# A change to a kernel

A Trainium2 kernel in raw Bass. Each change is traced through the code before it is run; then its result is given, and at the end why.

## The inputs

From the reference program:

~~~python
D_MODEL = 1024
BATCH = 1
SEQ = 256
DEPTH = 2
PLE_DIM = 256
D_FF = 2816
EPS = 1e-6
Q_BLOCK = 128
A_HEADS = 8
A_HEAD_DIM = 64
MOBA_BLOCK = 256
MOBA_TOPK = 3
MOBA_Q_CHUNK = 16
B_HEADS = 8
MLA_Q_RANK = 256
MLA_KV_RANK = 128
MLA_NOPE = 64
MLA_ROPE = 32
MLA_V = 64
ROPE_THETA = 10000.0
T5_BUCKETS = 32
T5_MAX_DIST = 128
C_HEADS = 16
C_HEAD_DIM = 64
A_WIDTH = A_HEADS * A_HEAD_DIM
B_WIDTH = B_HEADS * MLA_V
AB_IN = 3 * A_WIDTH + MLA_Q_RANK + MLA_KV_RANK + MLA_ROPE
AB_OUT = A_WIDTH + B_WIDTH
C_WIDTH = C_HEADS * C_HEAD_DIM
C_IN = 3 * C_WIDTH + C_HEADS
N_EVEN = (DEPTH + 1) // 2
N_ODD = DEPTH // 2
kernel_name = 'hybrid_moba_mla_fox_macaron'
F32 = jnp.float32
_drawn_inputs = setup_inputs
def setup_inputs(seed: int = 0) -> dict:
    key = jax.random.key(seed)
    ks = iter(jax.random.split(key, 32))
    def w(shape, fan_in):
        return jax.random.normal(next(ks), shape, F32) * fan_in ** -0.5
    def gain(shape):
        return 1.0 + 0.02 * jax.random.normal(next(ks), shape, F32)
    return {
        'x': jax.random.normal(next(ks), (BATCH, SEQ, D_MODEL), F32),
        'p': jax.random.normal(next(ks), (DEPTH, BATCH, SEQ, PLE_DIM), F32),
        't5_bias': 0.5 * jax.random.normal(next(ks), (T5_BUCKETS, A_HEADS), F32),
        'ff1_norm': gain((DEPTH, D_MODEL)),
        'ff1_w_in': w((DEPTH, D_MODEL, 2 * D_FF), D_MODEL),
        'ff1_w_out': w((DEPTH, D_FF, D_MODEL), D_FF),
        'mix_norm': gain((DEPTH, D_MODEL)),
        'ff2_norm': gain((DEPTH, D_MODEL)),
        'ff2_w_in': w((DEPTH, D_MODEL, 2 * D_FF), D_MODEL),
        'ff2_w_out': w((DEPTH, D_FF, D_MODEL), D_FF),
        'ple_norm': gain((DEPTH, D_MODEL)),
        'ple_w_gate': w((DEPTH, D_MODEL, D_MODEL), D_MODEL),
        'ple_w_proj': w((DEPTH, PLE_DIM, D_MODEL), PLE_DIM),
        'ab_w_in': w((N_EVEN, D_MODEL, AB_IN), D_MODEL),
        'mla_q_norm': gain((N_EVEN, MLA_Q_RANK)),
        'mla_w_uq': w((N_EVEN, MLA_Q_RANK, B_HEADS * (MLA_NOPE + MLA_ROPE)), MLA_Q_RANK),
        'mla_kv_norm': gain((N_EVEN, MLA_KV_RANK)),
        'mla_w_ukv': w((N_EVEN, MLA_KV_RANK, B_HEADS * (MLA_NOPE + MLA_V)), MLA_KV_RANK),
        'ab_w_out': w((N_EVEN, AB_OUT, D_MODEL), AB_OUT),
        'fox_w_in': w((N_ODD, D_MODEL, C_IN), D_MODEL),
        'fox_b_f': 3.0 + 0.5 * jax.random.normal(next(ks), (N_ODD, C_HEADS), F32),
        'fox_w_out': w((N_ODD, C_WIDTH, D_MODEL), C_WIDTH),
        'final_norm': gain((D_MODEL,)),
    }
def setup_inputs(seed=0):
    import zlib
    import numpy as np
    out = dict(_drawn_inputs(seed))
    spreads = {}
    factors = {'ff1_norm': 5.525,
     'mix_norm': 5.899,
     'ff2_norm': 5.978,
     'ple_norm': 8.0,
     'mla_q_norm': 8.0,
     'mla_kv_norm': 8.0,
     'final_norm': 2.828}
    for name, (base, spread) in spreads.items():
        noise = np.random.default_rng([zlib.crc32(name.encode()), seed]).standard_normal(out[name].shape)
        drawn = base * np.exp(spread * noise) if base else spread * noise
        out[name] = jnp.asarray(drawn.astype(out[name].dtype))
    for name, factor in factors.items():
        out[name] = (out[name] * factor).astype(out[name].dtype)
    return out
~~~

## The kernel

This version passes the check below. Parts that the changes do not touch are left out, as marked.

~~~python
import concourse.bass as bass
from concourse import mybir
from concourse.alu_op_type import AluOpType as ALU
from contextlib import ExitStack
P = 128
T = 2
SEQ = T * P
D = 1024
KD = D // P
FF = 2816
PAIRS = FF // 256
LAYERS = 2
RING = 3
UNIT = 2048
HALF = UNIT // 2
EPS = 1e-6
A_HEADS, A_DIM = 8, 64
B_HEADS, NOPE, ROPE, VDIM = 8, 64, 32, 64
Q_RANK, KV_RANK = 256, 128
QK_B = NOPE + ROPE
C_HEADS, C_DIM = 16, 64
AUG = 2
MLA_C = Q_RANK + KV_RANK + ROPE
HEADS = 16
BIG = 3.0e38
FFN_UNITS = 3 * PAIRS
AB1 = D
AB2 = 3 * A_HEADS * A_DIM + MLA_C - D
WIDTHS = []
START = {}
def _lay_out_units():
    def phase(name, widths):
        START[name] = len(WIDTHS)
        WIDTHS.extend(widths)
    for layer in range(LAYERS):
# ... lines 36 to 52 left out
N_UNITS = len(WIDTHS)
def program(nc, x_in, p_in, t5_bias, ff1_norm, ff1_w_in, ff1_w_out, mix_norm, ff2_norm, ff2_w_in,
# ... lines 55 to 58 left out
    ACT = mybir.ActivationFunctionType
    AX = mybir.AxisListType
    ctx = ExitStack()
    with ctx:
        def sb(name, shape, dt=f32):
            return ctx.enter_context(nc.sbuf_tensor(name, shape, dt))
        def sem(name):
            return ctx.enter_context(nc.semaphore(name))
# ... lines 67 to 70 left out
        xg = sb("xg", [P, T, D])
# ... lines 72 to 80 left out
        rstd = sb("rstd", [P, T])
# ... lines 82 to 113 left out
        ident = sb("ident", [P, P])
# ... lines 115 to 122 left out
        t5_dram = nc.dram_tensor("t5_scratch", [A_HEADS, P, 512], f32, kind="Internal")
        bank = [ctx.enter_context(nc.psum_tensor(f"bank{i}", [P, 512], f32)) for i in range(8)]
        GATE, UP = bank[4], bank[5]
# ... lines 126 to 137 left out
        x_ready = sem("x_ready")
        meansq_ready = sem("meansq_ready")
        rstd_ready = sem("rstd_ready")
# ... lines 141 to 145 left out
        xg_ready = sem("xg_ready")
# ... lines 147 to 155 left out
        gated = sem("gated")
# ... lines 157 to 176 left out
        staged = sem("staged")
        qkT_done = sem("qkT_done")
        qkT_copied = sem("qkT_copied")
        logits_done = sem("logits_done")
        biased = sem("biased")
        max_done = sem("max_done")
        exp_done = sem("exp_done")
        probsT_done = sem("probsT_done")
        probsT_copied = sem("probsT_copied")
        inv_done = sem("inv_done")
        pv_done = sem("pv_done")
        head_done = sem("head_done")
        out_stored = sem("out_stored")
        def Y0(t):
            return [bank[2 * t][:, :], bank[2 * t + 1][:, :]]
        def Z0(t):
            return [bank[4 + 2 * t][:, :], bank[5 + 2 * t][:, :]]
        FINAL = 4 * LAYERS
        CONSTS = 10
        F_Z, F_ABS, F_EXP, F_LN, F_LOG = range(5)
        F_STEPS = 4
        ATTENTION_BANKS = ({"T": 4, "S": 6, "P": 2, "O": 0}, {"T": 2, "S": 0, "P": 6, "O": 4})
        PARTS = ((0, 0), (1, 0), (0, 1), (1, 1))
        def parts(b):
            return PARTS if b < FINAL else ((0, 0), (0, 1), (1, 0), (1, 1))
        norm_gain = []
        for layer in range(LAYERS):
            norm_gain += [ff1_norm[layer:layer + 1, :], mix_norm[layer:layer + 1, :],
                          ff2_norm[layer:layer + 1, :], ple_norm[layer:layer + 1, :]]
        norm_gain.append(final_norm.unsqueeze(0))
        def t_index(b):
            layer, k = divmod(b, 4)
            return 5 * layer + (k if k < 2 else k + 1)
        block = ctx.enter_context(nc.Block())
        @block.sync
        def _(sp):
            def load(n, source, i=0):
                if n >= RING:
                    sp.wait_ge(lo_split, 2 * (n - RING + 1) + 2 * RING * i)
                chunks = source.shape[1]
                sp.dma_start(raw[:, n % RING, 0:WIDTHS[n]].rearrange("p (k c) -> p k c", k=chunks),
                             source).then_inc(raw_landed[n % RING], 16)
            def rows(w, k0, nk, c0, width):
                return w[k0 * P:(k0 + nk) * P, c0:c0 + width].rearrange("(k p) c -> p k c", p=P)
            def load_x(c):
                for t in range(T):
                    cols = slice(c * 512, (c + 1) * 512)
                    sp.dma_start(x[:, t, cols], x_in[0, t * P:(t + 1) * P, cols]).then_inc(x_landed[c], 16)
            load_x(0)
            for layer in range(LAYERS):
# ... lines 227 to 231 left out
                    def gate_u(i):
                        return w_in[:, :, bass.ds(i * 256, 256)]
                    def up_u(i):
                        return w_in[:, :, bass.ds(i * 256 + FF, 256)]
                    def down_u(i):
                        return w_out[:, bass.ds(i * 2, 2), :]
# ... lines 238 to 270 left out
                            load(START["fox_q2"] + j, rows(fox_w_in[0], 4 + 2 * j, 2, 0, D))
                        for c, name in enumerate(("fox_k", "fox_v")):
                            for j in range(4):
                                load(START[name] + j, rows(fox_w_in[0], 2 * j, 2, (c + 1) * D, D))
                    if half == 0:
                        w = (ab_w_out, fox_w_out)[layer][0]
                        for j in range(4):
                            load(START["out", layer] + j, rows(w, 2 * j, 2, 0, D))
                for j in range(4):
                    load(START["gate", layer] + j, rows(ple_w_gate[layer], 2 * j, 2, 0, D))
                load(START["proj", layer], rows(ple_w_proj[layer], 0, 2, 0, D))
            for part, (t, c) in enumerate(parts(FINAL)):
                sp.wait_ge(xg_ready, 4 * FINAL + part + 1)
                sp.dma_start(out[0, t * P:(t + 1) * P, c * 512:(c + 1) * 512],
                             xg[:, t, c * 512:(c + 1) * 512]).then_inc(out_stored, 16)
            sp.wait_ge(out_stored, 16 * 4)
        @block.gpsimd
        def _(pool):
            for c, landed in enumerate((half_gain_landed, gain_landed[0])):
                cols = slice(c * 512, (c + 1) * 512)
                pool.dma_start(gain[:, 0, cols], norm_gain[0][:, cols].partition_broadcast(P)).then_inc(landed, 16)
            pool.dma_start(upper[:, :], c_upper).then_inc(upper_landed, 16)
            pool.dma_start(p_sb, p_in.rearrange("l b (t q) c -> q (l b) t c", q=P)).then_inc(const_landed, 16)
            pool.dma_start(t5_sb[:, :], t5_bias).then_inc(const_landed, 16)
            pool.dma_start(onehot, c_onehot).then_inc(const_landed, 16)
# ... lines 296 to 303 left out
            def load_gain(b):
                pool.wait_ge(xg_ready, 4 * (b - 1))
                pool.dma_start(gain[:, b % 2, :], norm_gain[b].partition_broadcast(P)).then_inc(
                    gain_landed[b % 2], 16)
            roots = [0]
            def inverse_root(to, mean, exponent):
                nc.gpsimd.tensor_scalar(mean, mean, EPS, None, ALU.add).then_inc(root_step, 1)
                roots[0] += 1
                pool.wait_ge(root_step, roots[0])
                return nc.gpsimd.tensor_tensor(to, mean, exponent, ALU.pow)
            def rstds(b):
                for t in range(T):
                    pool.wait_ge(meansq_ready, T * b + t + 1)
                    last = inverse_root(rstd[:, t:t + 1], meansq[:, t:t + 1], minus_half[:, 0:1])
                    if b == FINAL:
                        last.then_inc(rstd_ready, 1)
                if b == FINAL:
                    return
                if b % 4 in (1, 3):
                    if b % 4 == 1:
# ... lines 324 to 326 left out
                        last = nc.gpsimd.tensor_scalar(q_rstd[:, :], rstd[:, :], -A_DIM ** -0.5, None, ALU.mult)
                    last.then_inc(rstd_ready, 1)
                else:
                    last.then_inc(root_step, 1)
# ... lines 331 to 335 left out
                    for t in range(T):
                        last = nc.gpsimd.tensor_scalar(diag[:, t, :], ident[:, :], rstd[:, t:t + 1], None, ALU.mult)
                    last.then_inc(rstd_ready, 1)
            def stage_heads(first, start, end, kinds):
                def stage_head(h, s, used):
                    if used is not None:
                        pool.wait_ge(qkT_done, used)
                    for j, (block0, width, column, source) in enumerate(kinds):
                        ins = nc.gpsimd.tensor_copy(stage[:, s, block0:block0 + T, column:column + width],
                                                    source(h))
                    ins.then_inc(staged, 1)
# ... lines 347 to 370 left out
            def rope_op(out_, a, b, op):
                nc.gpsimd.tensor_tensor(out_, a, b, op).then_inc(rope_step, 1)
                steps[0] += 1
            def rotate(x1, x2, co, si, tmp):
                if steps[0]:
                    pool.wait_ge(rope_step, steps[0])
                rope_op(tmp[0], x1, co, ALU.mult)
                rope_op(tmp[1], x2, si, ALU.mult)
                rope_op(tmp[2], x1, si, ALU.mult)
                rope_op(tmp[3], x2, co, ALU.mult)
                pool.wait_ge(rope_step, steps[0])
                rope_op(x1, tmp[0], tmp[1], ALU.subtract)
                rope_op(x2, tmp[2], tmp[3], ALU.add)
# ... lines 384 to 396 left out
            def rotate_q(t):
                wide = [P, B_HEADS, half]
                rotate(q_b[:, t, :, NOPE:NOPE + half], q_b[:, t, :, NOPE + half:QK_B],
                       cos[:, t:t + 1, :].to_broadcast(wide), sin[:, t:t + 1, :].to_broadcast(wide),
                       [rope_t[:, j, :, :] for j in range(4)])
# ... lines 402 to 433 left out
        def _(pe):
            Y = [[bank[0], bank[1]], [bank[2], bank[3]]]
            Z = [[bank[4], bank[5]], [bank[6], bank[7]]]
            ROW = bank[7]
            def product(out_, a_hi, a_lo, b_hi, b_lo, start, stop):
                nc.tensor.matmul(out_, a_hi, b_hi, start=start, stop=False)
                nc.tensor.matmul(out_, a_hi, b_lo, start=False, stop=False)
                return nc.tensor.matmul(out_, a_lo, b_hi, start=False, stop=stop)
# ... lines 442 to 455 left out
            def transpose_part(source, part, banks):
                t, c = PARTS[part]
                for k in range(4):
                    ins = nc.tensor.transpose(banks[t][c][:, k * P:(k + 1) * P],
                                              source[:, t, c * 512 + k * P:c * 512 + (k + 1) * P], ident[:, :])
                ins.then_inc(t_done, 1)
            def closing_unit(n, hi, lo, k0, first, b):
                s, width = n % RING, WIDTHS[n] // 2
                pe.wait_ge(lo_split, 2 * (n + 1))
                for part, (t, c) in enumerate(parts(b)):
                    for k in range(2):
                        c0 = k * width + 512 * c
                        ins = product(Y[t][c][:, :], hi[:, k0 + k, t * P:(t + 1) * P],
                                      lo[:, k0 + k, t * P:(t + 1) * P],
                                      w_hi[:, s, c0:c0 + 512], w_lo[:, s, c0:c0 + 512],
                                      start=first and k == 0, stop=k == 1)
                    ins.then_inc(y_part if part < 3 else unit_used, 1)
                    if part and b < FINAL:
                        pe.wait_ge(xg_ready, 4 * b + part)
                        transpose_part(xg, part - 1, Y)
            def last_part(b):
                pe.wait_ge(xg_ready, 4 * b + 4)
                transpose_part(xg, 3, Y)
            def narrow_unit(n, target, i=0, b=None, chunks=range(KD)):
                s = n % RING
                hi = w_hi[:, s, :].rearrange("p (k c) -> p k c", k=KD)
                lo = w_lo[:, s, :].rearrange("p (k c) -> p k c", k=KD)
                for k in chunks:
                    if k == 0:
                        pe.wait_ge(lo_split, i * (2 * RING) + (2 * n + 1))
                    if k == KD // 2:
                        pe.wait_ge(lo_split, i * (2 * RING) + (2 * n + 2))
                    if b is not None and k == 0:
                        pe.wait_ge(h_lo_ready, 4 * t_index(b) + 2)
                    if b is not None and k == 2:
                        if b == 0:
                            pe.wait_ge(xg_ready, 3)
                            transpose_part(xg, 2, Y)
                        last_part(b)
                    if b is not None and k == KD // 2:
                        pe.wait_ge(h_lo_ready, 4 * t_index(b) + 4)
                    for g in range(2):
                        dst = target[:, g * SEQ:(g + 1) * SEQ]
                        w = slice(g * P, (g + 1) * P)
                        first, last = k == 0 and g == 0, k == KD - 1
                        nc.tensor.matmul(dst, hi[:, k, w], h_hi[:, k, :], start=first, stop=False,
                                         skip_group_check=True)
                        nc.tensor.matmul(dst, hi[:, k, w], h_lo[:, k, :], start=False, stop=False,
                                         skip_group_check=True)
                        ins = nc.tensor.matmul(dst, lo[:, k, w], h_hi[:, k, :], start=False, stop=last,
# ... lines 506 to 508 left out
            def ffn(f):
                n, p0 = START["ffn", f], PAIRS * f
                b = 4 * (f // 2) + 2 * (f % 2)
                def gate(n, pair, i=0, b=None, chunks=range(KD)):
                    if pair > 0:
                        pe.wait_ge(gate_scaled, i + pair)
                    narrow_unit(n, GATE, i, b, chunks)
                def up(n, pair, i=0, chunks=range(KD)):
                    if pair > 0:
                        pe.wait_ge(hid_done, i + pair)
                    narrow_unit(n, UP, i, None, chunks)
                def down(n, pair, i=0, first=False):
                    pe.wait_ge(hid_lo_done, i + (pair + 1))
                    wide_unit(n, hid_hi, hid_lo, 0, Y, first, False, i)
                if f:
                    gate(n, p0, 0, b, range(KD // 2))
                    up(n + 1, p0, 0, range(KD // 2))
                    gate(n, p0, 0, b, range(KD // 2, KD))
                else:
                    gate(n, p0, 0, b)
                    up(n + 1, p0, 0, range(KD // 2))
                pe.wait_ge(rstd_ready, b + 1)
                if f == 0:
                    pe.wait_ge(upper_landed, 16)
                for t in range(T):
                    ins = nc.tensor.matmul(ROW[:, t * P:(t + 1) * P], upper[:, 0:P], diag[:, t, :], start=True,
                                           stop=True)
                ins.then_inc(row_done, 1)
                up(n + 1, p0, 0, range(KD // 2, KD))
                if f == 0:
                    pe.wait_ge(const_landed, 16 * CONSTS)
                    transpose_embeddings(0, bank[6])
                gate(n + 2, p0 + 1)
                if f == 0:
                    pe.wait_ge(row_copied, 1)
                    transpose_embeddings(1, bank[7])
                down(n + 3, p0, first=True)
                if f == 0:
                    pe.wait_ge(pT_lo_done, 1)
                    nc.tensor.matmul(bank[6][0:A_HEADS, :], t5_sb[:, :], onehot, start=True,
                                     stop=True).then_inc(t5_done, 1)
                up(n + 4, p0 + 1)
                with pe.Fori(0, PAIRS - 3) as i:
                    gate(n + 5, p0 + 2, i)
                    down(n + 6, p0 + 1, i)
                    up(n + 7, p0 + 2, i)
                gate(n + 29, p0 + PAIRS - 1)
                up(n + 30, p0 + PAIRS - 1)
                down(n + 31, p0 + PAIRS - 2)
                pe.wait_ge(hid_lo_done, p0 + PAIRS)
                closing_unit(n + 32, cT_hi, cT_lo, 0, False, b + 1)
            def transpose_embeddings(layer, to):
                for k in range(2):
                    for t in range(T):
                        ins = nc.tensor.transpose(to[:, k * SEQ + t * P:k * SEQ + (t + 1) * P],
                                                  p_sb[:, layer, t, k * P:(k + 1) * P], ident[:, :])
                ins.then_inc(pT_done, 1)
            def project(name, banks, units=range(4), r=None, b=None):
                for j in units:
                    if r is not None and j in (0, 2):
                        pe.wait_ge(h_lo_ready, 4 * r + 2 + j)
                    wide_unit(START[name] + j, h_hi, h_lo, 2 * j, banks, j == 0, j == 3)
                    if b is not None and j == 0:
                        last_part(b)
            def transposes(h, s, at, banks):
                pe.wait_ge(staged, at(h + 1))
                if h >= 2:
                    pe.wait_ge(qkT_copied, at(h - 1))
                dt = QK_B if h < HEADS else C_DIM + AUG
                for j in range(4):
                    ins = nc.tensor.transpose(bank[banks["T"] + s][0:dt, j * P:(j + 1) * P],
                                              stage[:, s, j, 0:dt], ident[:, :])
                ins.then_inc(qkT_done, 1)
            def logits(h, s, at, banks, biased_before=1):
                d = A_DIM if h < A_HEADS else QK_B if h < HEADS else C_DIM + AUG
                lg = bank[banks["S"] + s]
                pe.wait_ge(qkT_copied, at(h + 1))
                if h >= 2:
                    pe.wait_ge(biased, at(h - biased_before))
                nc.tensor.matmul(lg[:, 0:SEQ], qkT[0:d, s, P:2 * P], qkT[0:d, s, 2 * P:4 * P],
                                 start=True, stop=True)
                nc.tensor.matmul(lg[:, SEQ:SEQ + P], qkT[0:d, s, 0:P], qkT[0:d, s, 2 * P:3 * P],
                                 start=True, stop=True).then_inc(logits_done, 1)
            def probabilities(h, s, at, banks):
                pe.wait_ge(exp_done, at(h + 1))
                for j in range(3):
                    ins = nc.tensor.transpose(bank[banks["P"] + s][:, j * P:(j + 1) * P],
                                              probs[:, s, j * P:(j + 1) * P], ident[:, :])
                ins.then_inc(probsT_done, 1)
            def values(h, s, at, banks, column):
                o = bank[banks["O"] + s]
                pe.wait_ge(probsT_copied, at(h + 1))
                v = [v_tok[:, t, bass.ds(column, 64)] for t in range(T)]
                nc.tensor.matmul(o[:, 0:64], probsT[:, s, 2 * P:3 * P], v[0], start=True, stop=True)
                nc.tensor.matmul(o[:, 64:128], probsT[:, s, 0:P], v[0], start=True, stop=False)
                nc.tensor.matmul(o[:, 64:128], probsT[:, s, P:2 * P], v[1], start=False,
                                 stop=True).then_inc(pv_done, 1)
            def open_heads(first, banks):
                now = lambda v: v
                transposes(first, 0, now, banks)
                transposes(first + 1, 1, now, banks)
                logits(first, 0, now, banks)
            def open_more_heads(first, banks):
                now = lambda v: v
                transposes(first + 2, 0, now, banks)
                logits(first + 1, 1, now, banks)
                transposes(first + 3, 1, now, banks)
            def heads_in_loop(first, heads, banks):
                with pe.Fori(0, heads // 2) as i:
                    at = lambda v: i * 2 + v
                    for s in range(2):
                        h = first + s
                        probabilities(h, s, at, banks)
                        logits(h + 2, s, at, banks, 0)
                        transposes(h + 4, s, at, banks)
                        values(h, s, at, banks, i * 128 + h % HEADS * 64)
            def last_heads(first, end, banks):
                now = lambda v: v
                layer_end = -(-end // HEADS) * HEADS
                for h in range(first, end):
                    probabilities(h, h % 2, now, banks)
                    if h + 2 < layer_end:
                        logits(h + 2, h % 2, now, banks)
                    if h == layer_end - 1:
                        pe.wait_ge(head_done, h)
                        transpose_part(xg, 0, Z)
                        transpose_part(xg, 1, Z)
                    if h + 4 < layer_end:
                        transposes(h + 4, h % 2, now, banks)
                    pe.wait_ge(head_done, h - 1)
                    values(h, h % 2, now, banks, h % HEADS * 64)
            pe.wait_ge(ident_landed, 16)
            for part in range(2):
                pe.wait_ge(xg_ready, part + 1)
                transpose_part(xg, part, Y)
            for layer in range(LAYERS):
                b = 4 * layer
                ffn(2 * layer)
                if layer == 0:
                    pe.wait_ge(pT_lo_done, 2)
                    pe.wait_ge(t5_row_done, 1)
                    project("ab2", Z, r=t_index(b + 1), b=b + 1)
                    project("ab1", Y, range(0, 2))
                    pe.wait_ge(mix_act, 1)
                    pe.wait_ge(mix_dve, 1)
                    for t in range(T):
                        pe.wait_ge(comp_ready, t + 1)
                        for k in range(3):
                            ins = nc.tensor.transpose(Z[t][0][:, k * P:(k + 1) * P],
                                                      comp_n[:, t, k * P:(k + 1) * P], ident[:, :])
                        ins.then_inc(cT_done, 1)
# ... lines 660 to 676 left out
                else:
# ... lines 678 to 718 left out
                    last_heads(2 * HEADS - 4, 2 * HEADS, banks)
                pe.wait_ge(head_done, HEADS * (layer + 1))
                transpose_part(xg, 2, Z)
                transpose_part(xg, 3, Z)
# ... lines 723 to 729 left out
        def _(act):
            def split(n, i=0):
                if n >= N_UNITS:
                    return
                s, half = n % RING, WIDTHS[n] // 2
                act.wait_ge(raw_landed[s], 16 * (n // RING + 1) + i * 16)
                if n >= RING:
                    act.wait_ge(unit_used, i * RING + (n - RING + 1))
                for j in range(2):
                    cols = slice(j * half, (j + 1) * half)
                    nc.scalar.copy(w_hi[:, s, cols], raw[:, s, cols]).then_inc(hi_split, 1)
            def splits_behind(name, count, first=0):
                for j in range(first, count):
                    split(START[name] + j + RING - 1)
            def mean_square(b, t):
                if b == 0:
                    act.wait_ge(x_landed[0], 16 * T)
                    act.wait_ge(x_landed[1], 16 * T)
                else:
                    act.wait_ge(x_ready, 4 * (b - 1) + (3 + t if b < FINAL else 2 + 2 * t))
                if b or t:
                    act.wait_ge(meansq_ready, T * b + t)
                nc.scalar.activation(junk[:, :], x[:, t, :], ACT.Square, scale=D ** -0.5,
                                     accum_out=meansq[:, t:t + 1]).then_inc(meansq_ready, 1)
            def input_hi(r, part, first_bank=0):
                act.wait_ge(t_done, 4 * r + part + 1)
                t, c = PARTS[part]
                nc.scalar.copy(h_hi[:, 4 * c:4 * c + 4, t * P:(t + 1) * P],
                               bank[first_bank + 2 * t + c][:, :].rearrange("p (k c) -> p k c", k=4)).then_inc(
                                   h_hi_ready, 1)
            def next_input(b, between=None):
                r = t_index(b)
                input_hi(r, 0)
                input_hi(r, 1)
                mean_square(b, 0)
                input_hi(r, 2)
                mean_square(b, 1)
                if between is not None:
                    split(between)
                input_hi(r, 3)
            def ffn(f):
                n, p0 = START["ffn", f], PAIRS * f
                def silu(pair, i=0):
                    act.wait_ge(gate_scaled, i + (pair + 1))
                    nc.scalar.activation(act_a[:, :], act_a[:, :], ACT.Silu).then_inc(silu_done, 1)
                def hidden_hi(pair, i=0, to=hid_hi):
                    act.wait_ge(hid_done, i + (pair + 1))
                    nc.scalar.copy(to[:, 0:2, :], hid[:, :].rearrange("p (g c) -> p g c", g=2)).then_inc(
                        hid_hi_done, 1)
                def embedding_hi(layer):
                    act.wait_ge(pT_done, layer + 1)
                    nc.scalar.copy(pT_hi[:, layer, :, :], bank[6 + layer][:, :].rearrange(
                        "p (k c) -> p k c", k=2)).then_inc(pT_hi_done, 1)
                split(n + 2)
                act.wait_ge(row_done, f + 1)
                nc.scalar.copy(rstd_row[:, :], bank[7][:, 0:SEQ]).then_inc(row_copied, 1)
                silu(p0)
                split(n + 3)
                hidden_hi(p0)
                if f == 0:
                    embedding_hi(0)
                split(n + 4)
                silu(p0 + 1)
                if f == 0:
                    embedding_hi(1)
                split(n + 5)
                split(n + 6)
                hidden_hi(p0 + 1)
                with act.Fori(0, PAIRS - 3) as i:
                    split(n + 7, i)
                    silu(p0 + 2, i)
                    split(n + 8, i)
                    split(n + 9, i)
                    hidden_hi(p0 + 2, i)
                split(n + 31)
                silu(p0 + PAIRS - 1)
                split(n + 32)
                hidden_hi(p0 + PAIRS - 1, 0, cT_hi)
                split(n + 33)
                split(n + 34)
            def copy_qkT(h, s, at):
                act.wait_ge(qkT_done, at(h + 1))
                if h >= 2:
                    act.wait_ge(logits_done, at(h - 1))
                d = QK_B if h < HEADS else C_DIM + AUG
                nc.scalar.copy(qkT[0:d, s, :],
                               bank[ATTENTION_BANKS[h // HEADS]["T"] + s][0:d, :]).then_inc(qkT_copied, 1)
            def exps(h, s, at):
                act.wait_ge(max_done, at(h + 1))
                nc.scalar.activation(probs[:, s, 0:SEQ], neg_logits[:, s, 0:SEQ], ACT.Exp, scale=-1.0,
                                     bias=neg_max[:, s, 1:2], accum_out=row_sum[:, s, 1:2])
                nc.scalar.activation(probs[:, s, SEQ:], neg_logits[:, s, SEQ:], ACT.Exp, scale=-1.0,
                                     bias=neg_max[:, s, 0:1], accum_out=row_sum[:, s, 0:1]).then_inc(exp_done, 1)
            def copy_probsT(h, s, at):
                act.wait_ge(probsT_done, at(h + 1))
                nc.scalar.copy(probsT[:, s, :],
                               bank[ATTENTION_BANKS[h // HEADS]["P"] + s][:, 0:384]).then_inc(probsT_copied, 1)
            def open_heads(first, end):
                for h in range(first, end):
                    copy_qkT(h, h % 2, lambda v: v)
            def heads_in_loop(first, heads):
                with act.Fori(0, heads // 2) as i:
                    for s in range(2):
                        copy_probsT(first + s, s, lambda v: i * 2 + v)
                        exps(first + 1 + s, 1 - s, lambda v: i * 2 + v)
                        copy_qkT(first + 4 + s, s, lambda v: i * 2 + v)
            def last_heads(first, end):
                layer_end = -(-end // HEADS) * HEADS
                for h in range(first, end):
                    copy_probsT(h, h % 2, lambda v: v)
                    if h + 1 < layer_end:
                        exps(h + 1, (h + 1) % 2, lambda v: v)
                    if h + 4 < layer_end:
                        copy_qkT(h + 4, h % 2, lambda v: v)
            tables = [0]
            def load_table(function):
                if tables[0]:
                    act.wait_ge(table_loaded, tables[0])
                nc.scalar.activation(table[:, :], minus_half[:, 0:1], function).then_inc(table_loaded, 1)
                tables[0] += 1
            act.dma_start(ident[:, :], c_ident).then_inc(ident_landed, 16)
            def split_first(half, landed):
                act.wait_ge(landed, 16)
                cols = slice(half * HALF, (half + 1) * HALF)
                nc.scalar.copy(w_hi[:, 0, cols], raw[:, 0, cols]).then_inc(hi_split, 1)
            input_hi(0, 0)
            input_hi(0, 1)
# ... lines 857 to 863 left out
            for layer in range(LAYERS):
# ... lines 865 to 867 left out
                if layer == 0:
                    splits_behind("ab2", 4, 1)
                    act.wait_ge(rstd_ready, b + 2)
                    act.wait_ge(unit_used, START["ab2"] + 4)
                    for t in range(T):
# ... lines 873 to 912 left out
                else:
                    splits_behind("fox_q", 2, 1)
                    splits_behind("fox_f", 1)
                    splits_behind("fox_q2", 2)
                    act.wait_ge(rstd_ready, b + 2)
                    act.wait_ge(unit_used, START["fox_q2"] + 2)
                    for t in range(T):
# ... lines 920 to 952 left out
                load_table(ACT.Sigmoid)
                splits_behind(("gate", layer), 4, 1)
                act.wait_ge(rstd_ready, b + 4)
                act.wait_ge(unit_used, START["gate", layer] + 4)
                for t, c in parts(b + 4):
                    nc.scalar.activation(xg[:, t, 512 * c:512 * (c + 1)], Z0(t)[c],
                                         ACT.Sigmoid, scale=rstd[:, t:t + 1]).then_inc(sig_done, 1)
                splits_behind(("proj", layer), 1)
                if layer + 1 < LAYERS:
                    next_input(b + 4)
            mean_square(FINAL, 0)
            mean_square(FINAL, 1)
        @block.vector
        def _(dve):
            def split(n, i=0, halves=(0, 1)):
                if n >= N_UNITS:
                    return
                s, half = n % RING, WIDTHS[n] // 2
                for j in halves:
                    dve.wait_ge(hi_split, i * (2 * RING) + (2 * n + j + 1))
                    cols = slice(j * half, (j + 1) * half)
                    nc.vector.tensor_tensor(w_lo[:, s, cols], raw[:, s, cols], w_hi[:, s, cols].bitcast(f32),
                                            ALU.subtract).then_inc(lo_split, 1)
            def splits_behind(name, count, first=0):
                for j in range(first, count):
                    split(START[name] + j + RING - 1)
            def times_gain(b, part):
                t, c = PARTS[part]
                cols = slice(512 * c, 512 * (c + 1))
                nc.vector.tensor_tensor(xg[:, t, cols], x[:, t, cols], gain[:, b % 2, cols],
                                        ALU.mult).then_inc(xg_ready, 1)
            def input_lo(r, part, first_bank=0):
                dve.wait_ge(h_hi_ready, 4 * r + part + 1)
                t, c = PARTS[part]
                to = slice(4 * c, 4 * c + 4), slice(t * P, (t + 1) * P)
                nc.vector.tensor_tensor(h_lo[:, to[0], to[1]],
                                        bank[first_bank + 2 * t + c][:, :].rearrange("p (k c) -> p k c", k=4),
                                        h_hi[:, to[0], to[1]].bitcast(f32), ALU.subtract).then_inc(h_lo_ready, 1)
            sums = [0]
            def next_input(b, closing, factor, between=None):
                for part, (t, c) in enumerate(parts(b)):
                    cols = slice(512 * c, 512 * (c + 1))
                    if factor is None:
                        dve.wait_ge(sig_done, 4 * (b // 4 - 1) + part + 1)
                    if part < 3:
                        sums[0] += 1
                        dve.wait_ge(y_part, sums[0])
                    else:
                        dve.wait_ge(unit_used, closing + 1)
                    if factor is None:
                        nc.vector.tensor_tensor(xg[:, t, cols], xg[:, t, cols], bank[2 * t + c][:, :],
                                                ALU.mult).then_inc(gated, 1)
                        dve.wait_ge(gated, 4 * (b // 4 - 1) + part + 1)
                        nc.vector.tensor_tensor(x[:, t, cols], x[:, t, cols], xg[:, t, cols],
                                                ALU.add).then_inc(x_ready, 1)
                    else:
                        nc.vector.scalar_tensor_tensor(x[:, t, cols], bank[2 * t + c][:, :], factor(t),
                                                       x[:, t, cols], ALU.mult, ALU.add).then_inc(x_ready, 1)
                    if b < FINAL:
                        dve.wait_ge(x_ready, 4 * (b - 1) + part + 1)
                        if part == 0:
                            dve.wait_ge(gain_landed[b % 2], 16 * (b // 2 + 1))
                        times_gain(b, part)
                        if part:
                            input_lo(t_index(b), part - 1)
                if between is not None:
                    split(between[0], 0, between[1])
                if b < FINAL:
                    input_lo(t_index(b), 3)
            def ffn(f):
                n, p0 = START["ffn", f], PAIRS * f
                b = 4 * (f // 2) + 2 * (f % 2)
                def scale_gate(n, pair, i=0):
                    dve.wait_ge(unit_used, i * RING + (n + 1))
                    nc.vector.tensor_tensor(act_a[:, :].rearrange("p (g c) -> p g c", g=2),
                                            GATE[:, :].rearrange("p (g c) -> p g c", g=2),
                                            rstd_row[:, :].unsqueeze(1).to_broadcast([P, 2, SEQ]),
                                            ALU.mult).then_inc(gate_scaled, 1)
                def hidden(n, pair, i=0, hi=hid_hi, lo=hid_lo):
                    dve.wait_ge(silu_done, i + (pair + 1))
                    dve.wait_ge(unit_used, i * RING + (n + 1))
                    nc.vector.tensor_tensor(hid[:, :], act_a[:, :], UP[:, :], ALU.mult).then_inc(hid_done, 1)
                    dve.wait_ge(hid_hi_done, i + (pair + 1))
                    nc.vector.tensor_tensor(lo[:, 0:2, :], hid[:, :].rearrange("p (g c) -> p g c", g=2),
                                            hi[:, 0:2, :].bitcast(f32), ALU.subtract).then_inc(hid_lo_done, 1)
                def embedding_lo(layer):
                    dve.wait_ge(pT_hi_done, layer + 1)
                    nc.vector.tensor_tensor(pT_lo[:, layer, :, :],
                                            bank[6 + layer][:, :].rearrange("p (k c) -> p k c", k=2),
                                            pT_hi[:, layer, :, :].bitcast(f32), ALU.subtract).then_inc(pT_lo_done, 1)
                split(n + 2)
                dve.wait_ge(row_copied, f + 1)
                scale_gate(n, p0)
                split(n + 3)
                hidden(n + 1, p0)
                if f == 0:
                    embedding_lo(0)
                split(n + 4)
                scale_gate(n + 2, p0 + 1)
                if f == 0:
                    embedding_lo(1)
                split(n + 5)
                if f == 0:
                    dve.wait_ge(const_landed, 16 * CONSTS)
                    dve.wait_ge(t5_done, 1)
                    nc.vector.tensor_tensor(t5_row, future, bank[6][0:A_HEADS, :], ALU.add).then_inc(t5_row_done, 1)
                split(n + 6)
                hidden(n + 4, p0 + 1)
                with dve.Fori(0, PAIRS - 3) as i:
                    split(n + 7, i)
                    scale_gate(n + 5, p0 + 2, i)
                    split(n + 8, i)
                    split(n + 9, i)
                    hidden(n + 7, p0 + 2, i)
                split(n + 31)
                scale_gate(n + 29, p0 + PAIRS - 1)
                split(n + 32)
                hidden(n + 30, p0 + PAIRS - 1, 0, cT_hi, cT_lo)
                split(n + 33)
                next_input(b + 1, n + 32, lambda t: half_rstd[:, t:t + 1], (n + 34, (0, 1)))
# ... lines 1073 to 1080 left out
                                        ALU.add).then_inc(biased, 1)
                dve.wait_ge(biased, at(h + 1))
                nc.vector.tensor_reduce(neg_max[:, s, 1:2], neg_logits[:, s, 0:SEQ], AX.X, ALU.min)
                nc.vector.tensor_reduce(neg_max[:, s, 0:1], neg_logits[:, s, SEQ:], AX.X,
                                        ALU.min).then_inc(max_done, 1)
            def invert(h, s, at):
                dve.wait_ge(exp_done, at(h + 1))
                nc.vector.reciprocal(row_inv[:, s, :], row_sum[:, s, :]).then_inc(inv_done, 1)
            def output(h, s, at, column):
                dve.wait_ge(pv_done, at(h + 1))
                dve.wait_ge(inv_done, at(h + 1))
                nc.vector.tensor_tensor(xg[:, :, bass.ds(column, 64)],
                                        bank[ATTENTION_BANKS[h // HEADS]["O"] + s][:, 0:P].rearrange(
                                            "p (t c) -> p t c", t=T),
                                        row_inv[:, s, :].unsqueeze(2).to_broadcast([P, T, 64]),
                                        ALU.mult).then_inc(head_done, 1)
            def heads_in_loop(first, heads):
                with dve.Fori(0, heads // 2) as i:
                    for s in range(2):
                        at = lambda v: i * 2 + v
                        invert(first + s, s, at)
                        maxima(first + 2 + s, s, at, i * 2 + (2 + s))
                        output(first + s, s, at, i * 128 + (first + s) % HEADS * 64)
            def last_heads(first, end):
                for h in range(first, end):
                    invert(h, h % 2, lambda v: v)
                    if h + 2 < -(-end // HEADS) * HEADS:
                        maxima(h + 2, h % 2, lambda v: v, h + 2)
                    output(h, h % 2, lambda v: v, h % HEADS * 64)
# ... lines 1110 to 1124 left out
            for layer in range(LAYERS):
                b = 4 * layer
                ffn(2 * layer)
                if layer == 0:
                    splits_behind("ab2", 4)
                    dve.wait_ge(rstd_ready, b + 2)
                    dve.wait_ge(unit_used, START["ab2"] + 4)
                    for t in range(T):
# ... lines 1133 to 1176 left out
                else:
# ... lines 1178 to 1181 left out
                    splits_behind("fox_q2", 1)
                    dve.wait_ge(rstd_ready, b + 2)
                    dve.wait_ge(fT_done, 1)
                    z = forget[:, F_Z, :, :]
# ... lines 1186 to 1207 left out
                    nc.vector.tensor_scalar(aug_q[:, :, :, 1], cum, -1.0, None, ALU.mult)
                    nc.vector.tensor_scalar(aug_k[:, :, :, 0], cum, -1.0, None, ALU.mult).then_inc(aug_ready, 1)
                    splits_behind("fox_k", 4, 3)
                    dve.wait_ge(unit_used, START["fox_k"] + 4)
# ... lines 1212 to 1229 left out
                splits_behind(("out", layer), 3)
                next_input(b + 2, START["out", layer] + 3, lambda t: 1.0, (up0, (0,)))
                split(up0, 0, (1,))
                ffn(2 * layer + 1)
                splits_behind(("gate", layer), 4)
                if layer + 1 < LAYERS:
                    up0 = START["ffn", 2 * layer + 2] + 1
                    next_input(b + 4, START["proj", layer], None, (up0, (0,)))
                    split(up0, 0, (1,))
                else:
                    next_input(b + 4, START["proj", layer], None)
            dve.wait_ge(gain_landed[FINAL % 2], 16 * (FINAL // 2 + 1))
            for t, c in parts(FINAL):
                if c == 0:
                    dve.wait_ge(rstd_ready, FINAL + t + 1)
                cols = slice(512 * c, 512 * (c + 1))
                nc.vector.scalar_tensor_tensor(xg[:, t, cols], x[:, t, cols], rstd[:, t:t + 1],
                                               gain[:, FINAL % 2, cols], ALU.mult, ALU.mult).then_inc(xg_ready, 1)
_INS = ["x", "p", "t5_bias", "ff1_norm", "ff1_w_in", "ff1_w_out", "mix_norm", "ff2_norm", "ff2_w_in",
        "ff2_w_out", "ple_norm", "ple_w_gate", "ple_w_proj", "ab_w_in", "mla_q_norm", "mla_w_uq",
        "mla_kv_norm", "mla_w_ukv", "ab_w_out", "fox_w_in", "fox_b_f", "fox_w_out", "final_norm"]
def constants():
    import math
    import numpy as np
    f = np.float32
    token = np.arange(P)
    upper = np.concatenate([np.ones((P, P), f), (token[:, None] <= token[None, :]).astype(f)], 1)
    triangle = np.where(token[None, :] > token[:, None], f(1e30), f(0))
    mask = np.concatenate([np.zeros((P, P), f), triangle, triangle], 1)
    half = ROPE // 2
    inv = (f(10000.0) ** (-np.arange(half, dtype=f) / f(half))).astype(f)
# ... lines 1261 to 1270 left out
def kernel(**inputs):
# ... lines 1272 to 1276 left out
    for name, a in [(n, np.ascontiguousarray(inputs[n])) for n in _INS] + list(constants().items()):
        arrays[f"in_{name}"] = a
        args.append(nc.dram_tensor(f"in_{name}", a.shape, mybir.dt.from_np(a.dtype), kind="ExternalInput").ap())
    out = nc.dram_tensor("out_x", (1, SEQ, D), mybir.dt.float32, kind="ExternalOutput").ap()
# ... lines 1281 to 1284 left out
~~~

## The check

Each version is built for the chip and then run in the instruction-level simulator with its race detector on. The run must end, and the outputs must be finite and agree with the reference within bounds. A version can fail by a data race, a semaphore race, a deadlock, NaN or inf, wrong values, a read of memory that it has not written, or a refusal by the build. The simulator fills memory that was never written with NaN and refuses most reads of bytes that still belong to an earlier tile.

## Change 1, to the kernel above

~~~diff
--- before.py
+++ after.py
@@ -186,6 +186,7 @@
         inv_done = sem("inv_done")
         pv_done = sem("pv_done")
         head_done = sem("head_done")
+        result_half = sem("result_half")
         out_stored = sem("out_stored")
         def Y0(t):
             return [bank[2 * t][:, :], bank[2 * t + 1][:, :]]
@@ -195,7 +196,11 @@
         CONSTS = 10
         F_Z, F_ABS, F_EXP, F_LN, F_LOG = range(5)
         F_STEPS = 4
+        WARM_UP = 14
         ATTENTION_BANKS = ({"T": 4, "S": 6, "P": 2, "O": 0}, {"T": 2, "S": 0, "P": 6, "O": 4})
+        def output_bank(h):
+            layer, last_two = h // HEADS, h % HEADS >= HEADS - 2
+            return (2 if layer and last_two else ATTENTION_BANKS[layer]["O"]) + h % 2
         PARTS = ((0, 0), (1, 0), (0, 1), (1, 1))
         def parts(b):
             return PARTS if b < FINAL else ((0, 0), (0, 1), (1, 0), (1, 1))
@@ -280,7 +285,12 @@
                     load(START["gate", layer] + j, rows(ple_w_gate[layer], 2 * j, 2, 0, D))
                 load(START["proj", layer], rows(ple_w_proj[layer], 0, 2, 0, D))
             for part, (t, c) in enumerate(parts(FINAL)):
-                sp.wait_ge(xg_ready, 4 * FINAL + part + 1)
+                if part < 2:
+                    sp.wait_ge(xg_ready, 4 * FINAL + part + 1)
+                elif part == 2:
+                    sp.wait_ge(result_half, 1)
+                else:
+                    sp.wait_ge(xg_ready, 4 * FINAL + 5)
                 sp.dma_start(out[0, t * P:(t + 1) * P, c * 512:(c + 1) * 512],
                              xg[:, t, c * 512:(c + 1) * 512]).then_inc(out_stored, 16)
             sp.wait_ge(out_stored, 16 * 4)
@@ -487,7 +497,7 @@
                         pe.wait_ge(lo_split, i * (2 * RING) + (2 * n + 2))
                     if b is not None and k == 0:
                         pe.wait_ge(h_lo_ready, 4 * t_index(b) + 2)
-                    if b is not None and k == 2:
+                    if b is not None and k == (2 if b else 1):
                         if b == 0:
                             pe.wait_ge(xg_ready, 3)
                             transpose_part(xg, 2, Y)
@@ -596,7 +606,7 @@
                                               probs[:, s, j * P:(j + 1) * P], ident[:, :])
                 ins.then_inc(probsT_done, 1)
             def values(h, s, at, banks, column):
-                o = bank[banks["O"] + s]
+                o = bank[output_bank(h)]
                 pe.wait_ge(probsT_copied, at(h + 1))
                 v = [v_tok[:, t, bass.ds(column, 64)] for t in range(T)]
                 nc.tensor.matmul(o[:, 0:64], probsT[:, s, 2 * P:3 * P], v[0], start=True, stop=True)
@@ -629,9 +639,10 @@
                     probabilities(h, h % 2, now, banks)
                     if h + 2 < layer_end:
                         logits(h + 2, h % 2, now, banks)
+                    if h == layer_end - 2:
+                        pe.wait_ge(head_done, h - 1)
+                        transpose_part(xg, 0, Z)
                     if h == layer_end - 1:
-                        pe.wait_ge(head_done, h)
-                        transpose_part(xg, 0, Z)
                         transpose_part(xg, 1, Z)
                     if h + 4 < layer_end:
                         transposes(h + 4, h % 2, now, banks)
@@ -641,6 +652,8 @@
             for part in range(2):
                 pe.wait_ge(xg_ready, part + 1)
                 transpose_part(xg, part, Y)
+            for _ in range(WARM_UP):
+                nc.tensor.transpose(bank[7][:, 0:P], ident[:, :], ident[:, :])
             for layer in range(LAYERS):
                 b = 4 * layer
                 ffn(2 * layer)
@@ -962,6 +975,9 @@
                     next_input(b + 4)
             mean_square(FINAL, 0)
             mean_square(FINAL, 1)
+            act.wait_ge(rstd_ready, FINAL + 2)
+            act.wait_ge(xg_ready, 4 * FINAL + 3)
+            nc.scalar.mul(xg[:, 1, 0:512], xg[:, 1, 0:512], rstd[:, 1:2]).then_inc(result_half, 1)
         @block.vector
         def _(dve):
             def split(n, i=0, halves=(0, 1)):
@@ -976,8 +992,8 @@
             def splits_behind(name, count, first=0):
                 for j in range(first, count):
                     split(START[name] + j + RING - 1)
-            def times_gain(b, part):
-                t, c = PARTS[part]
+            def times_gain(b, part, order=0):
+                t, c = parts(order)[part]
                 cols = slice(512 * c, 512 * (c + 1))
                 nc.vector.tensor_tensor(xg[:, t, cols], x[:, t, cols], gain[:, b % 2, cols],
                                         ALU.mult).then_inc(xg_ready, 1)
@@ -1090,7 +1106,7 @@
                 dve.wait_ge(pv_done, at(h + 1))
                 dve.wait_ge(inv_done, at(h + 1))
                 nc.vector.tensor_tensor(xg[:, :, bass.ds(column, 64)],
-                                        bank[ATTENTION_BANKS[h // HEADS]["O"] + s][:, 0:P].rearrange(
+                                        bank[output_bank(h)][:, 0:P].rearrange(
                                             "p (t c) -> p t c", t=T),
                                         row_inv[:, s, :].unsqueeze(2).to_broadcast([P, T, 64]),
                                         ALU.mult).then_inc(head_done, 1)
@@ -1239,12 +1255,18 @@
                 else:
                     next_input(b + 4, START["proj", layer], None)
             dve.wait_ge(gain_landed[FINAL % 2], 16 * (FINAL // 2 + 1))
-            for t, c in parts(FINAL):
-                if c == 0:
-                    dve.wait_ge(rstd_ready, FINAL + t + 1)
+            for c in range(2):
+                dve.wait_ge(rstd_ready, FINAL + 1)
                 cols = slice(512 * c, 512 * (c + 1))
-                nc.vector.scalar_tensor_tensor(xg[:, t, cols], x[:, t, cols], rstd[:, t:t + 1],
+                nc.vector.scalar_tensor_tensor(xg[:, 0, cols], x[:, 0, cols], rstd[:, 0:1],
                                                gain[:, FINAL % 2, cols], ALU.mult, ALU.mult).then_inc(xg_ready, 1)
+            dve.wait_ge(x_ready, 4 * FINAL)
+            for part in (2, 3):
+                times_gain(FINAL, part, FINAL)
+            dve.wait_ge(rstd_ready, FINAL + 2)
+            dve.wait_ge(xg_ready, 4 * FINAL + 4)
+            nc.vector.tensor_scalar(xg[:, 1, 512:1024], xg[:, 1, 512:1024], rstd[:, 1:2], None,
+                                    ALU.mult).then_inc(xg_ready, 1)
 _INS = ["x", "p", "t5_bias", "ff1_norm", "ff1_w_in", "ff1_w_out", "mix_norm", "ff2_norm", "ff2_w_in",
         "ff2_w_out", "ple_norm", "ple_w_gate", "ple_w_proj", "ab_w_in", "mla_q_norm", "mla_w_uq",
         "mla_kv_norm", "mla_w_ukv", "ab_w_out", "fox_w_in", "fox_b_f", "fox_w_out", "final_norm"]
~~~

### Trace

1. The hunks in order.
- New semaphore `result_half`.
- `WARM_UP = 14` and `output_bank(h)`, which sends layer 1's last two heads to banks 2 and 3.
- SP's final stores wait on `xg_ready` 33, 34, `result_half` 1 and `xg_ready` 37.
- In `narrow_unit`, for b = 0, the transposes of parts 2 and 3 move from k = 2 to k = 1.
- `values` and `output` use `output_bank(h)`.
- `last_heads` moves `transpose_part(xg, 0, Z)` one head earlier, and the wait becomes `h - 1`.
- Fourteen transposes of `ident` go into bank 7.
- ACT gains a multiply in place on `xg[:, 1, 0:512]`.
- `times_gain` gets `order`.
- DVE's final block is rewritten.

2. `result_half`: one increment (ACT) and one wait (SP, value 1). Two sources cannot meet it. The complete list of semaphores is partly left out, but one more name against the 256 on the core, of which some are reserved, is a small step.

3. Could `k == (2 if b else 1)` deadlock or touch a live bank? For b = 0 PE runs k = 0 after `lo_split` 1 and `h_lo_ready` 2. At k = 1 it waits for `xg_ready` 3, transposes into Y[0][1] = bank 1, then in `last_part` waits for `xg_ready` 4 and transposes into bank 3. Parts 0 and 1 sit in banks 0 and 2, so nothing unread is overwritten. The chunk k = 1 increments no semaphore (`ins` is the unit's last matmul), so any DVE work needed for `xg_ready` 4 had the same set of PE increments available at k = 2. The `h_lo_ready` 4 wait at k = 4 still follows the transposes. For b > 0 the value stays 2, inside `range(KD // 2)`. No cycle arises.

4. `output_bank`, by hand. Layer 0: h = 14 gives `layer` 0, so bank 0 + h % 2, as before. Layer 1: h = 28 gives 28 % 16 = 12, bank 4; h = 29 gives bank 5; h = 30 gives bank 2; h = 31 gives bank 3. Inside the hardware loops h is the static `first + s`; the loop issues `transposes(h + 4, ...)`, so its dynamic heads cannot reach the last four of the layer, and `last_heads(2 * HEADS - 4, 2 * HEADS, banks)` covers 28 to 31. The producer and the reader call the same function, so both sides agree.

5. Are banks 2 and 3 free for values(30) and values(31)? In layer 1 they are T banks. Their last writers are transposes(30) and transposes(31); the reader is ACT's `copy_qkT`. PE's logits(30), issued at h = 28, waits for `qkT_copied` 31, and logits(31) at h = 29 waits for 32. Both come earlier on PE than values(30). The first matmul uses `start=True`, and the accumulating pair on columns 64:128 is adjacent, so the written bits are right. Then who overwrites banks 2 and 3? The out projection into Y follows `pe.wait_ge(head_done, HEADS * (layer + 1))`, which is 32, by which time outputs 30 and 31 have been read. The exact projection lines are left out, but they come after that wait.

6. The moved part 0, layer 1, h = 30: PE waits for `head_done` 29, so outputs of heads 0 to 28 are complete. Part 0 goes into Z[0][0] = bank 4. Its last occupant is head 28, already read; head 30 no longer uses it. The source, columns 0:512 of xg at t = 0, holds heads 16 to 23, finished. Output 29 writes columns 832:896, which are disjoint, and reads bank 5.
Layer 0, h = 14: `head_done` 13; bank 4 is the T bank of even heads. Its last use, head 14, was copied before logits(14), issued at h = 12. Columns 0:512 are heads 0 to 7, complete.

7. Part 1 loses its own `pe.wait_ge(head_done, h)`. What did that wait protect? It writes bank 6 from xg t = 1, columns 0:512.
Layer 1: bank 6 is the P bank of even heads, last written by probabilities(30). Its reader is `copy_probsT(30)`; values(30), at the end of iteration 30, waits for `probsT_copied` 31, before part 1 at h = 31.
Layer 0: bank 6 is the S bank of even heads, last logits(14), read by DVE's `maxima(14)`. probabilities(14) waits for `exp_done` 15, which follows `max_done` 15, which follows `biased` 15. The bank is read out in both layers (part of `maxima` is left out, but its read of the logits is what feeds `biased`).

8. Parts 2 and 3 still come after `head_done` 16 or 32: bank 5 (O of head 29, or T) and bank 7 (P of head 31, copied since values(31) waited for 32; or S of head 15, biased before `exp_done` 16). The order of `t_done` increments is still parts 0, 1, 2, 3, so `input_hi` finds the counts it expects. Does PE's wait for 29 at h = 30 hang? output(28) needs `pv_done` 29 from values(28), already issued, and maxima(30) needs logits(30), issued at h = 28. It cannot.

9. Warm-up: `nc.tensor.transpose(bank[7][:, 0:P], ident[:, :], ident[:, :])` comes after `ident_landed` 16, with fp32 into fp32 PSUM as the other transposes. Bank 7's first reader is ACT's copy to `rstd_row` after `row_done`, whose matmuls use `start=True` on columns 0:256, overwriting. TensorE matmuls complete in program order per the Trainium skill's TensorE page, so those stale identity values cannot land late. Nothing else on the printed lines touches bank 7 there.

10. Final counts. Eight inputs at four each bring `xg_ready` to 32. DVE's first loop gives 33 and 34, `times_gain(FINAL, 2, FINAL)` 35, part 3 36, `tensor_scalar` 37. `parts(8)` is (0,0), (0,1), (1,0), (1,1), so part 2 is t = 1, c = 0 and part 3 is t = 1, c = 1. SP stores (0,0) at 33, (0,1) at 34, (1,0) on `result_half` and (1,1) at 37: each the right bytes. Existing callers get `parts(0)` = PARTS.

11. Hazards there. `rstd_ready` has 8 from b = 0 to 7 and one per t at FINAL: 9 and 10. The t = 0 writes follow 9, which follows mean_square(FINAL, 0), which waited for `x_ready` 30. The t = 1 gains wait for `x_ready` 32, so the last `x + xg` reads of xg are over. ACT waits for 10 and 35 before its multiply; DVE's later writes are to columns 512:1024, disjoint. DVE waits for `xg_ready` 36 before reading its own output, covering the same-engine read that the skill's VectorE page says the drain does not protect. In place with identical start and pattern is not the shifted overlap that fails.

12. Deadlock at the end? ACT issues both mean squares before its new waits, so Pool can reach 10; DVE reaches 35 without ACT's multiply. No cycle is formed. Operand legality: ScalarE with a `[128,1]` scale on SBUF is allowed, and activation with `scale=rstd[:, t:t + 1]` is already used; whether the `mul` wrapper takes an AP is not printed, though it is the same multiply. The result x·gain·rstd differs from the old order only by rounding.

13. No fault was found. The riskiest access is the new use of banks 2 and 3 with the earlier write of bank 4, closed by logits' `pe.wait_ge(qkT_copied, at(h + 1))` and `pe.wait_ge(head_done, h - 1)`. Small doubt remains over the scalar `mul` operand and unseen lines. The forecast is a pass.

Verdict before the run: it passes the check (chance of passing: 91 in 100).

### Result

The version passed the check.

## Why change 1 passed

A near version failed with a data race:

~~~text
RaceCondition: Single-core race (core 0)
READ(x) without proper synchronization with prior op WRITE(x) which is DVE instruction #784, but this READ is only synchronized with DVE instructions through #783.
Prior Instruction I-6603 : DVE TensorTensor wait:S[gated]>=8 out=[dt.float32@x_set+1536:[[2048, 128], [1, 512]]] in=[dt.float32@x_set+1536:[[2048, 128], [1, 512]], dt.float32@xg_set+1536:[[2048, 128], [1, 512]]] op=AluOpType.add  update:S[x_ready]++1
Current Instruction I-6610 : DVE TensorTensor out=[dt.float32@xg_set+1536:[[2048, 128], [1, 512]]] in=[dt.float32@x_set+1536:[[2048, 128], [1, 512]], dt.float32@gain_set+512:[[2048, 128], [1, 512]]] op=AluOpType.mult  update:S[xg_ready]++1
~~~

From that version to this one:

~~~diff
--- before.py
+++ after.py
@@ -197,4 +197,5 @@
         F_Z, F_ABS, F_EXP, F_LN, F_LOG = range(5)
         F_STEPS = 4
+        WARM_UP = 14
         ATTENTION_BANKS = ({"T": 4, "S": 6, "P": 2, "O": 0}, {"T": 2, "S": 0, "P": 6, "O": 4})
         def output_bank(h):
@@ -652,4 +653,6 @@
                 pe.wait_ge(xg_ready, part + 1)
                 transpose_part(xg, part, Y)
+            for _ in range(WARM_UP):
+                nc.tensor.transpose(bank[7][:, 0:P], ident[:, :], ident[:, :])
             for layer in range(LAYERS):
                 b = 4 * layer
@@ -1258,4 +1261,5 @@
                 nc.vector.scalar_tensor_tensor(xg[:, 0, cols], x[:, 0, cols], rstd[:, 0:1],
                                                gain[:, FINAL % 2, cols], ALU.mult, ALU.mult).then_inc(xg_ready, 1)
+            dve.wait_ge(x_ready, 4 * FINAL)
             for part in (2, 3):
                 times_gain(FINAL, part, FINAL)
~~~

The place most easily broken is the rewritten tail on DVE. `times_gain(FINAL, part, FINAL)` reads `x[:, 1, cols]`, which DVE itself wrote just before in `next_input` with `.then_inc(x_ready, 1)`. In the earlier kernel every final read of x stood behind `dve.wait_ge(rstd_ready, FINAL + t + 1)`; for t = 1 that value follows `mean_square(FINAL, 1)`, which waited for `x_ready` 32. The change reads t = 1 before that wait, so it needs its own: `dve.wait_ge(x_ready, 4 * FINAL)`, 32, all four closing adds.

The near version lacks this line. Its message names the pair: the add I-6603, waiting on `gated` 8 and writing x at offset 1536 (t = 1, columns 512:1024), and the multiply I-6610 reading the same bytes for `xg_ready`, synchronised only through DVE #783 while the write is #784. That is part 3.

The rule, in the message and in the Trainium skill's VectorE page: issue order on DVE does not make a same-engine read-after-write safe; a semaphore wait does. The later in-place product has its own wait, `dve.wait_ge(xg_ready, 4 * FINAL + 4)`. The near version also lacks the warm-up transposes, which the message does not involve.

On a chip. No chip run of this version is shown, and a pass in the simulator leaves that open.

The trace in hindsight. Step 11 decided it: "the t = 1 gains wait for `x_ready` 32". It mentions only the old reads of xg, though the same wait also orders the read of x, the pair in the message. The counts 33 to 37, `rstd_ready` 9 and 10, and banks 2 to 5 recount correctly. The pass settles step 12's doubt about `nc.scalar.mul` with an AP operand as far as build and simulator go. Steps 5 and 7 rested partly on left-out projection and `maxima` lines.

To carry over. When a change moves a DVE read ahead of a wait that indirectly covered DVE's own earlier write, check that a new wait counts that write's completion, to its last increment.
